# A change to a kernel

A Trainium2 kernel in Tile. Each change is traced through the code before it is run; then its result is given, and at the end why.

## The inputs

From the reference program:

~~~python
D_MODEL = 2048
BATCH = 1
SEQ = 256
DEPTH = 2
GRID_W = 64
CTX_LEN = 256
HEAD_DIM = 128
GDN_HEADS = 8
NA_HEADS = 8
GDN_WIDTH = GDN_HEADS * HEAD_DIM
NA_WIDTH = NA_HEADS * HEAD_DIM
GDN_CONV = 5
GDN_CHUNK = 64
NA_KH = 8
NA_KW = 16
SC_CONV = 3
FFN_HIDDEN = -(-8 * D_MODEL // (3 * 256)) * 256
ROPE_THETA = 10000.0
NORM_EPS = 1e-6
EVEN_SEGS = (GDN_WIDTH, GDN_WIDTH, NA_WIDTH, NA_WIDTH, 2 * GDN_HEADS, 2 * GDN_HEADS, GDN_WIDTH, NA_WIDTH, GDN_WIDTH)
N_CTX_SEGS = 6
kernel_name = 'hybrid_gdn_natten_shortconv_dit'
_drawn_inputs = setup_inputs
def setup_inputs(seed: int = 0) -> dict:
    key = jax.random.key(seed)
    ks = iter(jax.random.split(key, 32))
    n_even, n_odd = (DEPTH + 1) // 2, DEPTH // 2
    f32 = jnp.float32
    d = D_MODEL
    def normal(shape, scale):
        return jax.random.normal(next(ks), shape, f32) * scale
    def gain(shape):
        return 1.0 + normal(shape, 0.02)
    dt = jnp.exp(jax.random.uniform(next(ks), (n_even, 2, GDN_HEADS), f32,
                                    minval=math.log(1e-3), maxval=math.log(1e-1)))
    a_log = jnp.log(jax.random.uniform(next(ks), (n_even, 2, GDN_HEADS), f32, minval=1.0, maxval=16.0))
    mix_w = GDN_WIDTH + NA_WIDTH
    return {
        'x': normal((BATCH, SEQ, d), 1.0),
        'c': normal((BATCH, d), 1.0),
        'ctx': normal((BATCH, CTX_LEN, d), 1.0),
        'c_ctx': normal((d,), 1.0),
        'ada_w': normal((DEPTH, d, 6 * d), 0.5 * d ** -0.5),
        'ada_b': normal((DEPTH, 6 * d), 0.02),
        'norm_mix': gain((DEPTH, d)),
        'norm_ffn': gain((DEPTH, d)),
        'ffn_w_gate': normal((DEPTH, d, FFN_HIDDEN), d ** -0.5),
        'ffn_w_up': normal((DEPTH, d, FFN_HIDDEN), d ** -0.5),
        'ffn_w_down': normal((DEPTH, FFN_HIDDEN, d), FFN_HIDDEN ** -0.5),
        'final_norm': gain((d,)),
        'ev_w_in': normal((n_even, d, sum(EVEN_SEGS)), d ** -0.5),
        'ev_conv': normal((n_even, GDN_CONV, 3 * GDN_WIDTH), GDN_CONV ** -0.5),
        'ev_a_log': a_log,
        'ev_dt_bias': dt + jnp.log(-jnp.expm1(-dt)),
        'ev_gdn_norm': gain((n_even, HEAD_DIM)),
        'ev_rpb': normal((n_even, NA_HEADS, 2 * NA_KH - 1, 2 * NA_KW - 1), 0.1),
        'ev_w_out': normal((n_even, mix_w, d), mix_w ** -0.5),
        'od_w_in': normal((n_odd, d, 3 * d), d ** -0.5),
        'od_conv': normal((n_odd, SC_CONV, d), SC_CONV ** -0.5),
        'od_w_out': normal((n_odd, d, d), d ** -0.5),
    }
def setup_inputs(seed=0):
    import zlib
    import numpy as np
    out = dict(_drawn_inputs(seed))
    spreads = {}
    factors = {'norm_mix': 4.565,
     'norm_ffn': 7.271,
     'final_norm': 2.784,
     'ev_gdn_norm': 8.0,
     'ev_rpb': 8.0}
    for name, (base, spread) in spreads.items():
        noise = np.random.default_rng([zlib.crc32(name.encode()), seed]).standard_normal(out[name].shape)
        drawn = base * np.exp(spread * noise) if base else spread * noise
        out[name] = jnp.asarray(drawn.astype(out[name].dtype))
    for name, factor in factors.items():
        out[name] = (out[name] * factor).astype(out[name].dtype)
    return out
~~~

## The kernel

This version passes the check below. Parts that the changes do not touch are left out, as marked.

~~~python
import math
from contextlib import ExitStack
import numpy as np
import concourse.bass as bass
import concourse.tile as tile
from concourse import mybir
import concourse._compat as _compat
def _warn_once_fixed(msg, *args, **kwargs):
    kwargs.pop("level", None)
_compat.warn_once_per_call_stack = _warn_once_fixed
_compat.log.warn_once_per_call_stack = _warn_once_fixed
try:
    bass.log.warn_once_per_call_stack = _warn_once_fixed
except Exception:
    pass
F32 = mybir.dt.float32
F32R = mybir.dt.float32r
AF = mybir.ActivationFunctionType
OP = mybir.AluOpType
AX = mybir.AxisListType
D = 2048
KT = D // 128
FH = 5632
FK = FH // 128
EPS = 1e-6
HD = 128
RAW = 4
G2 = 4
XDT = 2
CV = 4
GH = 6
YO = (2, 0, 1, 3)
NPT = 1
P_INV = (30, 32, 82, 84)
AB = 6
AHEAD = 6
LAG = 3
LATER = 2
R_QB = 0.6
R_KB = 1.8
R_ZA = 1.5
R_WO = 2.0
NST = 3
TAIL = 2
HEAD = 2
PO = 96
PS0 = 255
PS1 = 160
PS = (PS0, PS1)
RAW2 = 6
SP2 = 4
C_KA, C_VA, C_KB, C_VB, C_AB, C_QA, C_QB, C_ZA = 0, 1024, 2048, 3072, 4096, 4128, 5152, 6176
CO = {}
_o = 0
for _n, _w in [("ident", 128), ("le", 128), ("ge", 128), ("gt", 128), ("lt", 128), ("ones", 128),
               ("cos", 128), ("sin", 128), ("band", 64), ("sel", 2), ("flip", 128), ("fold", 32), ("pick", 15)]:
    CO[_n] = (_o, _w)
    _o += _w
NCST = _o
def shape_constants():
# ... lines 61 to 63 left out
    def put(n, a):
        o, w = CO[n]
        t[:, o:o + w] = a
# ... lines 67 to 70 left out
    put("lt", p < f)
    put("ones", 1.0)
    inv = (np.float32(10000.0) ** (-np.arange(32, dtype=np.float32) / np.float32(32))).astype(np.float32)
    tok = np.arange(256)
# ... lines 75 to 89 left out
def body(tc, x, c, ctx, c_ctx, ada_w, ada_b, norm_mix, norm_ffn, ffn_w_gate, ffn_w_up, ffn_w_down,
# ... lines 91 to 93 left out
    PE, ACT, DVE, POOL, SP = nc.tensor, nc.scalar, nc.vector, nc.gpsimd, nc.sync
    PSUM = bass.MemoryType.PSUM
    Stack = ExitStack
    root = Stack()
    class Rows:
        def __init__(self, p):
            self.p = p
        def tile(self, shape, dtype, **kw):
            n = int(np.prod(shape[1:]))
            m = -(-n // 16) * 16
            if m == n:
                return self.p.tile(shape, dtype, **kw)
            t = self.p.tile([shape[0], m], dtype, **kw)[:, 0:n]
            if len(shape) == 2:
                return t
            names = "abcd"[:len(shape) - 1]
            return t.rearrange(f"p ({' '.join(names)}) -> p {' '.join(names)}", **dict(zip(names, shape[1:])))
    def pool(name, bufs=1, stack=root, **kw):
        if kw.get("space") is not bass.MemoryType.DRAM:
            kw.setdefault("reuse_waits", "tile")
        p = stack.enter_context(tc.tile_pool(name=name, bufs=bufs, **kw))
        return p if "space" in kw else Rows(p)
    cpool = pool("const")
    edge = pool("edge", side="right").p.tile([128, 120], F32, name="edge")
# ... lines 118 to 122 left out
    dram = pool("scratch", space=bass.MemoryType.DRAM)
    def mmt():
        return mm.tile([128, 512], F32, name="mm", tag="mm")
    small = [sm]
    def smt():
        small.append(small.pop(0))
        return small[0].tile([128, 512], F32, name="sm", tag="sm")
    flip = [0]
    def copy(dst, src):
        flip[0] ^= 1
        if flip[0]:
            ACT.activation(dst, src, AF.Copy)
        else:
            DVE.tensor_copy(dst, src)
    def acopy(dst, src):
        ACT.activation(dst, src, AF.Copy)
    def split(hi, lo, src, eng=None):
        ACT.activation(hi, src, AF.Copy)
        (eng or DVE).tensor_tensor(lo, src, hi, op=OP.subtract)
    cs = cpool.tile([128, NCST], F32, name="cs")
    def C(n):
        o, w = CO[n]
        return cs[:, o:o + w]
    ident = C("ident")
    pick = cpool.tile([128, 15], F32R, name="pick")
    ones = C("ones")
    def transpose(dst, src):
        n = src.shape[0]
        return PE.transpose(dst, src, ident[:n, :n])
    cT = cpool.tile([128, 32], F32, name="cT")
    vecT = cpool.tile([128, 112], F32, name="vecT")
    evcT = cpool.tile([128, 120], F32, name="evcT")
    sh0 = cpool.tile([128, KT, 2], F32, name="sh0")
    sc0 = cpool.tile([128, KT, 2], F32, name="sc0")
# ... lines 157 to 160 left out
    for l_, s_ in ((0, 3), (1, 0), (1, 3)):
        shc[l_, s_] = cpool.tile([128, KT], F32, name=f"sh{l_}{s_}")
        scc[l_, s_] = cpool.tile([128, KT], F32, name=f"sc{l_}{s_}")
    gcol[0, 2] = cpool.tile([128, KT], F32, name="g02")
    for l_, s_ in ((0, 2), (0, 5), (1, 2), (1, 5)):
        row_d[l_, s_] = dram.tile([16, 128], F32, name=f"row{l_}{s_}")
    def rstd(pool_, ss, shape, n, mean, tag):
        v = pool_.tile(shape, F32, name=tag + "v", tag=tag + "v", bufs=1)
        s = pool_.tile(shape, F32, name=tag + "s", tag=tag + "s", bufs=1)
        r = pool_.tile(shape, F32, name=tag + "r", tag=tag + "r", bufs=2)
        DVE.tensor_scalar(v, ss, 1.0 / mean, EPS, op0=OP.mult, op1=OP.add)
        ACT.activation(s, v, AF.Sqrt)
        DVE.reciprocal(r, s)
        DVE.tensor_tensor(s, r, r, op=OP.mult)
        DVE.scalar_tensor_tensor(s, s, -0.5, v, op0=OP.mult, op1=OP.mult)
        DVE.scalar_tensor_tensor(r, s, 1.5, r, op0=OP.add, op1=OP.mult)
        return r
    def load_w(segs, k0, nk):
        W = sum(s[2] for s in segs)
        raw = wp["pool"].tile([128, nk, W], F32, name="raw", tag="raw", bufs=wp["raw"])
        o = 0
        for ap, c0, w in segs:
            SP.dma_start(raw[:, :, o:o + w], ap.rearrange("(k p) n -> p k n", p=128)[:, k0:k0 + nk, c0:c0 + w])
            o += w
        return raw.rearrange("p k n -> p (k n)")
    last_lo = [None]
    def split_w(raw, behind=None):
        hi = wp["pool"].tile([128, 1024], F32R, name="whi", tag="whi", bufs=wp["split"])
        lo = wp["pool"].tile([128, 1024], F32R, name="wlo", tag="wlo", bufs=wp["split"])
        with Stack() as order:
            for ins in behind or ():
                order.enter_context(tc.issue_after(ins.ins))
            acopy(hi, raw)
            last_lo[0] = DVE.tensor_tensor(lo, raw, hi, op=OP.subtract).ins
        return hi, lo
    def w_steps(segs, ks, behind=None):
        W = sum(s[2] for s in segs)
        nk = 1024 // W
        for g in range(0, len(ks), nk):
            assert ks[g + nk - 1] == ks[g] + nk - 1
            hi, lo = split_w(load_w(segs, ks[g], nk), behind if g // nk in (2, 3) else None)
            for j in range(nk):
                yield ks[g] + j, hi[:, j * W:(j + 1) * W], lo[:, j * W:(j + 1) * W]
    last_mm = [None]
# ... lines 205 to 217 left out
    def tm_stream(segs, ks, lhs, toks, evac, normed=None):
        head = HEAD if normed else 1
        W = sum(s[2] for s in segs)
        nb = W // 512
        ps = [[None] * nb for _ in toks]
        for i, group in grouped(((k, (hi, lo) + lhs(k)) for k, hi, lo in w_steps(segs, ks, normed)), len(ks), head):
            last = i == len(ks) - 1
            if not last:
                for ti, t in enumerate(toks if group else ()):
                    for g, (hi, lo, lh, ll) in enumerate(group):
                        first = i < head and g == 0
                        a, b = lh(t), ll(t)
                        for n in range(nb):
                            if first:
                                ps[ti][n] = mmt()
                            PE.matmul(ps[ti][n], a, hi[:, n * 512:(n + 1) * 512], start=first, stop=False)
                            PE.matmul(ps[ti][n], a, lo[:, n * 512:(n + 1) * 512], start=False, stop=False)
                        for n in range(nb):
                            last_mm[0] = PE.matmul(ps[ti][n], b, hi[:, n * 512:(n + 1) * 512], start=False, stop=False).ins
            else:
                for ti, t in enumerate(toks):
                    for n in range(nb):
                        for hi, lo, lh, ll in group:
                            c_ = slice(n * 512, (n + 1) * 512)
                            PE.matmul(ps[ti][n], lh(t), hi[:, c_], start=False, stop=False)
                            PE.matmul(ps[ti][n], lh(t), lo[:, c_], start=False, stop=False)
                            PE.matmul(ps[ti][n], ll(t), hi[:, c_], start=False, stop=hi is group[-1][0])
                        evac(ti, n, ps[ti][n])
            yield
    def fm_stream(segs, ks, ws, evac, bank=None):
        nf = sum(s[2] for s in segs) // 128
        ps = [None] * nf
        for i, group in grouped(((k, (k, hi, lo)) for k, hi, lo in w_steps(segs, ks)), len(ks)):
            for f in range(nf):
                if i == 0:
                    ps[f] = (bank or mmt)()
                for g, (k, hi, lo) in enumerate(group):
                    a, b = hi[:, f * 128:(f + 1) * 128], lo[:, f * 128:(f + 1) * 128]
                    if i == 0:
                        PE.matmul(ps[f][:, 0:len(ws) * 256], a, h0[:, 0:len(ws) * 256], start=True, stop=False)
                    for j, (wt, mv) in enumerate(((a, h_hi), (a, h_lo), (b, h_hi))):
                        for n, w in enumerate(ws):
                            if j or i:
                                last_mm[0] = PE.matmul(ps[f][:, n * 256:(n + 1) * 256], wt, mv(w, k), start=False,
                                                       stop=i == len(ks) - 1 and g == len(group) - 1 and j == 2 and w == ws[-1]).ins
                if i == len(ks) - 1:
                    evac(f, ps[f])
            yield
    def ada_done(l, seg, kind, gamma, fs_, p):
        if kind == "sc":
            DVE.scalar_tensor_tensor(scc[l, seg - 1][:, fs_], p, 1.0, gamma[:, fs_], op0=OP.add, op1=OP.mult)
        else:
            DVE.tensor_copy((shc if kind == "sh" else gcol)[l, seg][:, fs_], p)
    closing = []
    def ada_job(pool_, l, seg, kind, gamma=None):
        wr = ada_w[l].rearrange("(k p) n -> p k n", p=128)
        def close(acc, blk):
            fs_ = slice(blk * 8, (blk + 1) * 8)
            at = pool_.tile([128, 32, 32], F32, name="accT", tag="accT", bufs=1)
            ar = pool_.tile([128, 8, 4], F32, name="accR", tag="accR", bufs=1)
            DVE.transpose(at.rearrange("p b r -> p (b r)"), acc)
            for _ in range(LATER):
                yield
            DVE.tensor_reduce(ar.rearrange("p k b -> p (k b)"), at, axis=AX.X, op=OP.add)
            for _ in range(LATER):
                yield
            p = smt()
            for b in range(4):
                PE.matmul(p[b * 32:b * 32 + 32, 0:8], C("fold"), ar[:, :, b], start=True, stop=True)
            if kind == "row":
                gc = pool_.tile([128, 8], F32, name="gcol8", tag="gcol8", bufs=1)
                acopy(gc, p[:, 0:8])
                pc = smt()
                transpose(pc[0:8, 0:128], gc)
                g = pool_.tile([16, 128], F32, name="grow", tag="grow", bufs=1)[0:8]
                acopy(g, pc[0:8, 0:128])
                ACT.dma_start(row_d[l, seg][fs_], g)
            else:
                ada_done(l, seg, kind, gamma, fs_, p[:, 0:8])
        for blk in range(2):
            c0 = seg * D + blk * 1024
            acc = pool_.tile([128, 1024], F32, name="acc", tag="acc", bufs=1)
            POOL.memset(acc, 0.0)
            SP.dma_start(acc[0:1, :], ada_b[l:l + 1, c0:c0 + 1024])
            for k in range(KT):
                raw = pool_.tile([128, 1024], F32, name="araw", tag="araw", bufs=2)
# ... lines 304 to 310 left out
    def ada_close():
        for _ in closing[0]:
            yield
    def ada_mixer(pool_, parts):
        wr = ada_w[0].rearrange("(k p) n -> p k n", p=128)
        blocks = [(seg, kind, gamma, b) for seg, kind, gamma in parts for b in range(4)]
        accs, raws = {}, {}
        def load(i):
            n, k = divmod(i, KT)
            if n >= len(blocks):
                return
            seg, b = blocks[n][0], blocks[n][3]
            c0 = seg * D + b * 512
            if not k:
                acc = accs[n] = pool_.tile([128, 512], F32, name="acc", tag="acc", bufs=2)
                POOL.memset(acc, 0.0)
                SP.dma_start(acc[0:1, :], ada_b[0:1, c0:c0 + 512])
            raws[i] = pool_.tile([128, 512], F32, name="araw", tag="araw", bufs=AB)
            SP.dma_start(raws[i], wr[:, k, c0:c0 + 512])
        def total(i):
            n, k = divmod(i, KT)
            with tc.issue_after(last_lo[0]):
                DVE.scalar_tensor_tensor(accs[n], raws.pop(i), cT[:, k:k + 1], accs[n], op0=OP.mult, op1=OP.add)
        def close(n):
            seg, kind, gamma, b = blocks[n]
            acc = accs.pop(n)
            p = smt()
            for f in range(4):
                PE.matmul(p[:, f:f + 1], acc[:, f * 128:(f + 1) * 128], ones[:, 0:1], start=True, stop=True)
            ada_done(0, seg, kind, gamma, slice(b * 4, b * 4 + 4), p[:, 0:4])
            if kind == "row" and b == 3:
                p = smt()
                transpose(p[0:16, 0:128], gcol[0, seg])
                g = pool_.tile([16, 128], F32, name="grow", tag="araw", bufs=AB)
                DVE.tensor_copy(g, p[0:16, 0:128])
                SP.dma_start(row_d[0, seg], g)
        for i in range(AHEAD):
            load(i)
        N = len(blocks) * KT
        for i in range(N + LAG):
            if i < N:
                total(i)
                load(i + AHEAD)
            if i >= KT + LAG - 1 and (i - LAG + 1) % KT == 0:
                close((i - LAG + 1) // KT - 1)
            yield
    def load_row(l, seg):
        r = rpool.tile([128, D], F32, name="row", tag="row", bufs=1)
        src = row_d[l, seg]
        ACT.dma_start(r, bass.AP(tensor=src.tensor, offset=src.offset, ap=[[0, 128], [1, D]]))
        return r
    class Pump:
        def __init__(self, jobs, steps, total):
            self.it = (s for j in jobs for s in j)
            self.rate = total / max(steps, 1)
            self.due = 0.0
            self.done = False
        def __call__(self, n=1):
            self.due += self.rate * n
            while self.due >= 1.0 and not self.done:
                self.due -= 1.0
                try:
                    next(self.it)
                except StopIteration:
                    self.done = True
        def finish(self):
            for _ in self.it:
                pass
            self.done = True
    later = []
    def defer(f, *args):
        later.append((f, args))
    def flush():
        while later:
            f, args = later.pop(0)
            f(*args)
    plan = []
    steps = [0]
    def drive(stream, pump=None, n=1, every=1, counts=False):
        for i, _ in enumerate(stream):
            steps[0] += counts
            while counts and plan and plan[0][0] <= steps[0]:
                plan.pop(0)[1]()
            if later and i % every == every - 1:
                f, args = later.pop(0)
                f(*args)
            if pump:
                pump(n)
    hlstk, hcstk = Stack(), Stack()
    hlp = pool("h_lat", stack=hlstk)
    hcp = pool("h_ctx", stack=hcstk)
    h0 = hlp.tile([128, 512], F32R, name="h0")
    hs_hi = (hlp.tile([128, KT - 1, 256], F32R, name="hlhi"), hcp.tile([128, KT - 1, 256], F32R, name="hchi"))
    hs_lo = (hlp.tile([128, KT, 256], F32R, name="hllo"), hcp.tile([128, KT, 256], F32R, name="hclo"))
    def h_hi(w, k):
        return hs_hi[w][:, k - 1, :] if k else h0[:, w * 256:(w + 1) * 256]
    def h_lo(w, k):
        return hs_lo[w][:, k, :]
    gdp = pool("gd", bufs=2, stack=hlstk, space=PSUM)
    def gdt():
        return gdp.tile([128, 512], F32, name="gd", tag="gd")
    st = Stack()
    sp = pool("start", stack=st, side="right")
    crow = sp.tile([32, 128], F32, name="crow")
    SP.dma_start(crow[0:16, :], c.rearrange("o (k p) -> (o k) p", p=128))
    SP.dma_start(crow[16:32, :], c_ctx.rearrange("(k p) -> k p", p=128))
    SP.dma_start(cs[:, 0:128], cst[:, 0:128])
    csil = sp.tile([32, 128], F32, name="csil")
# ... lines 419 to 422 left out
    cT2 = sp.tile([128, KT, 32], F32, name="cT2")
    POOL.memset(cT2, 0.0)
    DVE.tensor_copy(cT2[:, :, 0:2], p[:, 0:32].rearrange("p (w k) -> p k w", w=2))
    xn = sp.tile([128, 4, D], F32, name="xn")
    vrow = sp.tile([112, 128], F32, name="vrow")
    erow = sp.tile([120, 128], F32, name="erow")
# ... lines 429 to 431 left out
    brow = sp.tile([32, 128], F32, name="brow")
    bT = sp.tile([128, 32], F32, name="bT")
# ... lines 434 to 439 left out
    wv = ev_w_in[0]
    ks = list(range(KT))
    def lhsh(k):
        return (lambda t: h_hi(t // 2, k)[:, (t % 2) * 128:(t % 2) * 128 + 128],
                lambda t: h_lo(t // 2, k)[:, (t % 2) * 128:(t % 2) * 128 + 128])
    def start_block(b):
        pr = smt()
        for g in range(0, KT, 4):
            raw = sp.tile([128, 4, 2, 256], F32, name="araw0", tag="araw0", bufs=4)
            for s in range(2):
                SP.dma_start(raw[:, :, s, :], adr[:, g:g + 4, s, b * 256:(b + 1) * 256])
            for j in range(4):
                PE.matmul(pr[32 * j:32 * j + 32, :], cT2[:, g + j, :], raw[:, j].rearrange("p s n -> p (s n)"),
                          start=g == 0, stop=g == KT - 4)
        return pr
    def start_tokens(b, pr, beside):
        mrow = sp.tile([128, 512], F32, name="mrow", tag="mrow", bufs=2)
# ... lines 457 to 470 left out
        for k in range(2 * b, 2 * b + 2):
# ... lines 472 to 474 left out
            for w in range(2):
                m = sp.tile([128, 256], F32, name="modt", tag="modt", bufs=4)
# ... lines 477 to 480 left out
    def token_stats():
# ... lines 482 to 484 left out
        ss = sp.tile([128, 4], F32, name="ss")
        junk = sp.tile([128, D], F32, name="junk")
# ... lines 487 to 501 left out
    alog = epool.tile([128, 16], F32, name="alog")
    dtb = epool.tile([128, 16], F32, name="dtb")
    gnb = epool.tile([128, 128], F32, name="gnb")
    scale = HD ** -0.5
    kd = dram.tile([128, 4, 8, 128], F32, name="kd")
    vd_ = dram.tile([128, 4, 8, 128], F32, name="vd_")
    kTd = dram.tile([128, 2, 8, 256], F32, name="kTd")
    qTd = dram.tile([128, 8, 256], F32, name="qTd")
    cosT, sinT = C("cos"), C("sin")
    def hslice(d_, t0, n, q):
        return d_[:, t0:t0 + n, q * 4:q * 4 + 4, :].rearrange("p t h e -> p t (h e)")
    def conv_silu(x_, seqs, ft):
        o = kvp.tile([128, 512], F32, name="cv", tag="cv", bufs=CV)[:, 0:seqs * 256]
        ov = o.rearrange("p (s t) -> p s t", s=seqs)
        xv = x_.rearrange("p (s t) -> p s t", s=seqs)
        def tap(i):
            return evcT[:, i * 24 + ft:i * 24 + ft + 1]
# ... lines 519 to 525 left out
    def head_evac(n, q, c0, done, sums):
        st_ = {}
        def f(i_, p):
            st_[i_] = kvp.tile([128, 512], F32, name="hst", tag="hst", bufs=6)[:, 0:n * 128]
            copy(st_[i_], p[:, 0:n * 128])
            if i_ < 3:
                return
            out_t = gw.tile([128, 4, 4, 128], F32, name="hq", tag="xdT", bufs=XDT)
            ss = kvp.tile([128, 4, 4], F32, name="hss", tag="hss", bufs=2) if sums else None
            cvs = {}
            def front(i):
                cvs[i] = conv_silu(st_[i], n // 2, c0 + q * 4 + i)
            def back(i):
                pt = smt()
                for t in range(n):
                    ins = transpose(pt[:, t * 128:(t + 1) * 128], cvs[i][:, t * 128:(t + 1) * 128])
                    if not t:
                        tc.keep_in_program_order(ins)
                acopy(out_t[:, 0:n, i, :], pt[:, 0:n * 128].rearrange("p (t e) -> p t e", t=n))
                if sums:
                    sq = kvp.tile([128, 128], F32, name="sq", tag="sq", bufs=1)
                    for t in range(n):
                        ACT.activation(sq, out_t[:, t, i, :], AF.Square, accum_out=ss[:, t, i:i + 1])
            for g_, i in ((front, 0), (front, 1), (front, 2), (back, 0), (front, 3), (back, 1), (None, 0), (back, 2), (back, 3)):
                if g_:
                    defer(g_, i)
                else:
                    defer(lambda: None)
            defer(done, out_t, ss)
        return f
    def normalise(xt, n, rs_):
        for t in range(n):
# ... lines 558 to 560 left out
            if t < 2:
# ... lines 562 to 564 left out
                r = kvp.tile([128, 2, 4, 64], F32, name="rope", tag="rope", bufs=1)
# ... lines 566 to 571 left out
    def to_features(dst, src, pst):
        for g in range(2):
            pt = pst()
            for i in range(2):
                for t in range(2):
                    transpose(pt[:, i * 256 + t * 128:i * 256 + (t + 1) * 128], src[:, t, g * 2 + i, :])
            copy(dst[:, g * 2:g * 2 + 2, :], pt.rearrange("p (i e) -> p i e", i=2))
    def ka_evac(q):
        def done(kt, ss):
            normalise(kt, 4, rstd(kvp, ss, [128, 4, 4], 16, 1.0, "rk"))
            SP.dma_start(hslice(kd, 0, 4, q), kt.rearrange("p t h e -> p t (h e)"))
        return head_evac(4, q, 0, done, True)
    def va_evac(q):
        def done(vt, ss):
            SP.dma_start(hslice(vd_, 0, 4, q), vt.rearrange("p t h e -> p t (h e)"))
        return head_evac(4, q, 8, done, False)
    def qa_evac(q):
        def done(qt, ss):
            rq = rstd(kvp, ss[:, 0:2], [128, 2, 4], 8, 1.0, "rq")
            DVE.tensor_scalar(rq, rq, scale, None, op0=OP.mult)
            normalise(qt, 2, rq)
            for g in range(2):
                qf = kvp.tile([128, 2, 256], F32, name="qf", tag="cv", bufs=CV)
                pt = smt()
                for i in range(2):
                    for t in range(2):
                        transpose(pt[:, i * 256 + t * 128:i * 256 + (t + 1) * 128], qt[:, t, g * 2 + i, :])
                copy(qf, pt.rearrange("p (i e) -> p i e", i=2))
                SP.dma_start(qTd[:, q * 4 + g * 2:q * 4 + g * 2 + 2, :], qf)
        return head_evac(2, q, 16, done, True)
    sums = start_block(0)
    token_stats()
    ka = [ka_evac(q) for q in range(2)]
    s0 = fm_stream([(wv, C_KA, 512)], ks, [0, 1], ka[0])
    s1 = fm_stream([(wv, C_KA + 512, 256)], ks, [0, 1], ka[1], gdt)
    def in_turn(*streams):
        while True:
            for s_ in streams:
                next(s_)
                yield
    both = in_turn(s0, s1)
    for b in range(8):
        start_tokens(b, sums, both if b else iter(()))
        if b < 7:
            sums = start_block(b + 1)
    st.close()
    rstk = Stack()
    adap = pool("ada", stack=rstk, side="right")
    gw = pool("gdn", stack=rstk, side="right")
    kvs = Stack()
    kvp = pool("kv", stack=kvs, side="right")
    ACT.dma_start(gnb, ev_gdn_norm[0:1, :].to_broadcast([128, 128]))
    ACT.dma_start(alog, ev_a_log.rearrange("o d h -> o (d h)").to_broadcast([128, 16]))
# ... lines 625 to 627 left out
    pump = Pump([ada_mixer(adap, [(2, "row", None), (3, "sh", None), (4, "sc", g_ffn[0])])], 1, 1)
    drive(fm_stream([(wv, C_KA + 768, 256)], ks, [0, 1], lambda f, p: ka[1](f + 2, p)), every=2)
    abstk = Stack()
    abp = pool("ab", stack=abstk)
    abr = gw.tile([128, KT, 32], F32, name="abr", tag="m2", bufs=G2)
    abw = gw.tile([128, KT, 64], F32R, name="abw", tag="ktok", bufs=1)
    ACT.dma_start(abr, wv.rearrange("(k p) n -> p k n", p=128)[:, :, C_AB:C_AB + 32])
    split(abw[:, :, 0:32], abw[:, :, 32:64], abr)
    pw = smt()
    for w in range(2):
        o = pw[:, w * 256:(w + 1) * 256]
        for k in ks:
            if k:
                PE.matmul(o[0:32], abw[:, k, 0:32], h_lo(w, k), start=False, stop=False)
            PE.matmul(o[0:64], abw[:, k, :], h_hi(w, k), start=k == 0, stop=k == KT - 1)
            if not k:
                PE.matmul(o[0:32], abw[:, k, 0:32], h_lo(w, k), start=False, stop=False)
    abs_ = gw.tile([64, 512], F32, name="abs", tag="m2", bufs=G2)
    acopy(abs_, pw[0:64, :])
    pab = smt()
    for t in range(4):
        PE.matmul(pab[:, t * 32:(t + 1) * 32], abs_[:, t * 128:(t + 1) * 128], C("fold")[0:64, :], start=True, stop=True)
    gsh = [128, 2, 4, 8]
    g_t = epool.tile(gsh, F32, name="g_t")
    beta = epool.tile(gsh, F32, name="beta")
    eg = epool.tile([128, 3, 2, 4, 8], F32, name="eg")
    negegc = epool.tile(gsh, F32, name="negegc")
    brest = epool.tile(gsh, F32, name="brest")
    epool.tile([128, 48], F32, name="pad_e")
    def gates():
        w = abp
        ab = w.tile([128, 4, 2, 2, 8], F32, name="ab")
        DVE.tensor_copy(ab, pab[:, 0:128].rearrange("p (t s d h) -> p t s d h", t=4, s=2, d=2))
        av = w.tile(gsh, F32, name="av")
        u = w.tile(gsh, F32, name="gu")
        z = w.tile(gsh, F32, name="gz")
        t2 = w.tile(gsh, F32, name="gt2")
        ea = w.tile([128, 16], F32, name="ea")
# ... lines 666 to 700 left out
    state = gw.tile([128, 2, 8, 128], F32, name="state")
    def g4(name, tag, bufs=1):
        return gw.tile([128, 1024], F32, name=name, tag=tag, bufs=bufs)
    def g2(name, bufs=G2):
        return gw.tile([128, 4, 128], F32, name=name, tag="m2", bufs=bufs)
    def decay(d, tt, q):
        gm = g2("gm")
        DVE.tensor_tensor(gm, C(("gt", "lt")[d])[:, None, :].to_broadcast([128, 4, 128]),
                          g_t[:, d, tt, q * 4:q * 4 + 4, None].to_broadcast([128, 4, 128]), op=OP.mult)
        pD = gdt()
        for i in range(4):
            PE.matmul(pD[:, i * 128:(i + 1) * 128], gm[:, i, :], C(("le", "ge")[d]), start=True, stop=True)
        em = g2("em")
        ACT.activation(em, pD.rearrange("p (i e) -> p i e", i=4), AF.Exp)
        return em
    def load_tok(tag, d_, t0, q):
        t = g4(tag, tag).rearrange("p (t h e) -> p t h e", t=2, h=4)
        SP.dma_start(t.rearrange("p t h e -> p t (h e)"), hslice(d_, t0, 2, q))
        return t
    def load_feat(tag, src, pool_=None, bufs=1):
        t = (pool_ or gw).tile([128, 1024], F32, name=tag, tag=tag, bufs=bufs).rearrange("p (h t) -> p h t", h=4)
        SP.dma_start(t, src)
        return t
    def chunk_matrices(seq):
        t0 = 2 * seq
        n64 = gw.tile([128, 16, 64], F32, name="n64", tag="n64", bufs=1)
        n32 = gw.tile([128, 16, 32], F32, name="n32", tag="n32", bufs=1)
        dgs = g4("dgs", "diag").rearrange("p (n c) -> p n c", n=32)
        for q in range(2):
# ... lines 730 to 733 left out
            if not seq:
                qT = load_feat("qT", qTd[:, q * 4:q * 4 + 4, :], lg, 1)
                ATs.append(lg.tile([128, 16, 128], F32, name="AT", tag="AT", bufs=2))
            for ti in range(2):
                tok = slice(ti * 128, ti * 128 + 128)
                nt = gw.tile([128, 2, 4, 128], F32, name="nt", tag="lsol", bufs=1)
# ... lines 740 to 767 left out
        nd64 = dram.tile([128, 16, 64], F32, name="nd64", tag="nd64", bufs=2)
        nd32 = dram.tile([128, 16, 32], F32, name="nd32", tag="nd32", bufs=2)
        SP.dma_start(nd64, n64)
        SP.dma_start(nd32, n32)
        dl = dram.tile([4, 32, 32, 32], F32, name="dl", tag="dl", bufs=2)
# ... lines 773 to 788 left out
        dz = dram.tile([2, 4, 2, 2, 8, 1024], F32, name="dz", tag="dz", bufs=2)
# ... lines 790 to 794 left out
    def load_offdiag(parts):
        n64 = gw.tile([128, 16, 64], F32, name="n64", tag="n64", bufs=1)
        n32 = gw.tile([128, 16, 32], F32, name="n32", tag="n32", bufs=1)
        SP.dma_start(n64, parts[0])
        SP.dma_start(n32, parts[1])
        return n64, n32
    def load_diag(dz, q):
        xd = g4("xd", "kT" if q else "diag").rearrange("p (n c) -> p n c", n=16)
        xdT = gw.tile([128, 16, 128], F32, name="xdT", tag="xdT", bufs=XDT)
        POOL.memset(xd, 0.0)
        POOL.memset(xdT, 0.0)
        for b in range(4):
            s_ = slice(b * 32, b * 32 + 32)
            c_ = slice((b % 2) * 32, (b % 2) * 32 + 32)
            for v, m_ in ((0, xd[s_, :, c_]), (1, xdT[s_, :, s_])):
                SP.dma_start(m_, dz[v, b, q].rearrange("d t (r c) -> r (d t) c", r=32))
        return xd, xdT
    def inverses(off, diag, q):
        n64, n32 = (t[:, q * 8:q * 8 + 8, :] for t in off)
        xd, xdT = diag
        for w, nn in ((32, n32), (64, n64)):
            pairs = [(d, 2 * pr + d, 2 * pr + 1 - d) for d in range(2) for pr in range(64 // w)]
            def blk(b):
                return slice(b * w, (b + 1) * w)
            def xc(b):
                return slice((b * w) % 64, (b * w) % 64 + w)
            Y = g2("Y").rearrange("p i e -> p (i e)")[:, 0:8 * w].rearrange("p (n c) -> p n c", n=8)
# ... lines 822 to 847 left out
    def scan(q, seq, xdT, AT=None, qT=None, kT=None, o_t=None):
        hs = [q * 4 + i for i in range(4)]
        if kT is None:
            kT = load_feat("kT", kTd[:, seq, q * 4:q * 4 + 4, :])
        ktok = load_tok("ktok", kd, 2 * seq, q)
        vtok = load_tok("vtok", vd_, 2 * seq, q)
        visited = set()
        for step in range(2):
            for d in range(2):
# ... lines 857 to 861 left out
                if not zero:
# ... lines 863 to 865 left out
                    R = g2("R")
# ... lines 867 to 918 left out
    lgs = Stack()
# ... lines 920 to 923 left out
    def latent_quad(q, xdT, AT):
        qT = load_feat("qT", qTd[:, q * 4:q * 4 + 4, :], lg, 1)
        kT = load_feat("kT", kTd[:, 0, q * 4:q * 4 + 4, :])
        o_t = lgo.tile([128, 2, 4, 128], F32, name="o_t", tag="o_t", bufs=2)
        scan(q, 0, xdT, AT, qT, kT, o_t)
        return o_t
    def latent_out(q, o_t):
        sso = gw.tile([128, 2, 4], F32, name="sso", tag="sso", bufs=1)
# ... lines 932 to 940 left out
        for g in range(2):
            pt = gdt()
            for i in range(2):
                for t in range(2):
                    transpose(pt[:, i * 256 + t * 128:i * 256 + (t + 1) * 128], o_t[:, t, g * 2 + i, :])
            split(yhi[q][:, g * 2:g * 2 + 2, :], ylo[q][:, g * 2:g * 2 + 2, :], pt.rearrange("p (i e) -> p i e", i=2))
    xdTs = []
    off = load_offdiag(parts)
    diag = [load_diag(parts[2], q) for q in range(2)]
    def first_inverse():
        xdTs.append(inverses(off, diag[0], 0))
    def second_inverse():
        nonlocal parts, off, diag
        xdTs.append(inverses(off, diag[1], 1))
        parts = chunk_matrices(0)
        for q in range(2):
            scan(q, 1, xdTs[q])
        xdTs.clear()
        off = load_offdiag(parts)
        diag = [load_diag(parts[2], q) for q in range(2)]
    def latents():
        xdTs.append(inverses(off, diag[1], 1))
        o_ts.extend(latent_quad(q, xdTs[q], ATs[q]) for q in range(2))
    o_ts = []
    plan += [(P_INV[0], first_inverse), (P_INV[1], second_inverse), (P_INV[2], first_inverse), (P_INV[3], latents)]
    kb_d = dram.tile([128, 8, 512], F32, name="kb_d")
    vb_d = dram.tile([128, 4, 1024], F32, name="vb_d")
    qb_d = dram.tile([128, 8, 256], F32, name="qb_d")
    def stage(dst, n, by=None):
        def f(i, *p):
            st_ = nsp.tile([128, 512], F32, name="nst", tag="nst", bufs=NST)[:, 0:n]
            if by is None:
                copy(st_, p[-1][:, 0:n])
            else:
                ACT.activation(st_, p[-1][:, 0:n], AF.Copy, scale=by)
            SP.dma_start(dst(i), st_)
        return f
    for q in range(2):
        drive(fm_stream([(wv, C_QB + q * 512, 512)], ks, [0], stage(lambda f: qb_d[:, q * 4 + f, :], 256, scale)), pump, R_QB, counts=True)
    for q in range(2):
        drive(fm_stream([(wv, C_KB + q * 512, 512)], ks, [0, 1], stage(lambda f: kb_d[:, q * 4 + f, :], 512)), pump, R_KB, counts=True)
        drive(tm_stream([(wv, C_VB + q * 512, 512)], ks, lhsh, [0, 1, 2, 3],
                        stage(lambda t: vb_d[:, t, q * 512:(q + 1) * 512], 512)), pump, R_KB, counts=True)
    lga.close()
    yp = pool("y", stack=lgs, side="right")
    gw.tile([128, 48], F32, name="pad_g")
    yhi, ylo = [], []
    for g in range(3):
        for l_, n_, tag in ((yhi, "yhi", "diag"), (ylo, "ylo", "lsol")):
            l_.append(gw.tile([128, 4, 256], F32R, name=n_, tag=tag, bufs=1) if g == 2 else
                      yp.tile([128, 4, 256], F32R, name=f"{n_}{g}"))
    hcstk.close()
    nastk = Stack()
    nap = pool("na", stack=nastk)
    yp = pool("y_na", stack=lgs, side="right")
    for l_, n_ in ((yhi, "yhi3"), (ylo, "ylo3")):
        l_.append(yp.tile([128, 4, 256], F32R, name=n_))
    bandf = C("band")
    turn = [0]
    def nat(h):
        turn[0] ^= 1
        return gdt() if h >= GH and turn[0] else smt()
    def na_scores(h):
        kb = nap.tile([128, 512], F32, name="kb", tag="kb", bufs=2)
        qb = nap.tile([128, 256], F32, name="qb", tag="qb", bufs=2)
        bq = nap.tile([128, 6, 64], F32, name="bq", tag="bq", bufs=3)
# ... lines 1007 to 1014 left out
        for t in range(2):
            p = nat(h)
            PE.matmul(p, qb[:, t * 128:(t + 1) * 128], kb, start=True, stop=False)
            PE.matmul(p[:, 0:256], C("flip"), bq[:, 2 - 2 * t:6 - 2 * t, :].rearrange("p s c -> p (s c)"),
                      start=False, stop=True)
            s = nap.tile([128, 512], F32, name="s", tag="s", bufs=4)
            m = nap.tile([128, 1], F32, name="m", tag="m", bufs=4)
            DVE.tensor_reduce(m, p, axis=AX.X, op=OP.max, negate=True)
            l = nap.tile([128, 1], F32, name="l", tag="l", bufs=4)
            ACT.activation(s, p, AF.Exp, bias=m, accum_out=l)
            DVE.reciprocal(l, l)
            DVE.tensor_scalar(s, s, l, None, op0=OP.mult)
            out_.append(s)
        return out_
    def na_values(h, ss):
        vb = nap.tile([128, 4, 128], F32, name="vb", tag="vb", bufs=2)
        SP.dma_start(vb, vb_d[:, :, h * 128:(h + 1) * 128])
        PT = nap.tile([128, 4, 256], F32, name="PT", tag="PT", bufs=NPT)
# ... lines 1033 to 1038 left out
        for j in range(4):
            PE.matmul(po[:, 0:256], vb[:, j, :], PT[:, j, :], start=j == 0, stop=j == 3)
        split(yhi[2 + h // 4][:, h % 4, :], ylo[2 + h // 4][:, h % 4, :], po[:, 0:256])
    zts, zq = [], {}
    def za_evac(ti, n, p):
        if n:
            o = nsp.tile([128, 512], F32, name="zst", tag="nst", bufs=NST)
        else:
            if not ti:
                zts.append(gw.tile([128, 2, 512], F32, name="zst", tag="n64", bufs=1))
            o = zts[0][:, ti, :]
        zq[ti, n] = o
        ACT.activation(o, p, AF.Silu)
        ov = o.rearrange("p (h e) -> p h e", h=4)
        DVE.tensor_tensor(ov, ov, gnb[:, None, :].to_broadcast([128, 4, 128]), op=OP.mult)
# ... lines 1054 to 1067 left out
    xs = rpool.tile([128, 2, D], F32, name="xs")
    rpool.tile([128, 80], F32, name="pad_r")
    ssx = rpool.tile([128, 2, 4], F32, name="ssx")
    ss2 = rpool.tile([128, 2], F32, name="ss2")
    jk = rpool.tile([128, 512], F32, name="jk")
    sqt = rpool.tile([128, 1], F32, name="sqt")
    def resid_evac(row, c0, gain=None):
        if c0:
            ACT.activation(sqt, ssx[:, 1, 1:2], AF.Sqrt)
        def f(ti, n, p):
            col = slice(c0 + n * 512, c0 + (n + 1) * 512)
            v = xs[:, ti, col]
            tmp = rpool.tile([128, 512], F32, name="rtmp", tag="rtmp", bufs=2)
            DVE.tensor_tensor(tmp, p, row[:, col], op=OP.mult)
            DVE.tensor_tensor(v, tmp, v, op=OP.add)
            ACT.activation(jk, v, AF.Square, accum_out=ssx[:, ti, col.start // 512:col.start // 512 + 1])
            if gain is not None:
                DVE.tensor_tensor(v, v, gain[:, col], op=OP.mult)
        return f
    def norm_row(t):
        DVE.tensor_reduce(ss2[:, t:t + 1], ssx[:, t, :], axis=AX.X, op=OP.add)
        return rstd(rpool, ss2[:, t:t + 1], [128, 1], 1, D, f"nx{t}")
    def norm_h(hi, lo, sc_, sh_):
# ... lines 1091 to 1093 left out
        for n in range(4):
            ks_ = slice(n * 4, n * 4 + 4)
            for t in range(2):
                if not n:
                    r[t] = norm_row(t)
                xt_ = pool_.tile([128, 512], F32, name="xc", tag="xc", bufs=4)
# ... lines 1100 to 1103 left out
                m = pool_.tile([128, 4, 128], F32, name="modt", tag="modt", bufs=2)
# ... lines 1105 to 1115 left out
    def split_on_the_fly(pool_, src):
        def f(k):
            hi = pool_.tile([128, 256], F32R, name="ahi", tag="ahi", bufs=3)
            lo = pool_.tile([128, 256], F32R, name="alo", tag="alo", bufs=3)
            s = src(k)
            if len(s.shape) == 3:
                split(hi.rearrange("p (t e) -> p t e", t=2), lo.rearrange("p (t e) -> p t e", t=2), s)
            else:
                split(hi, lo, s)
            return lambda t: hi[:, t * 128:(t + 1) * 128], lambda t: lo[:, t * 128:(t + 1) * 128]
        return f
    def lhso(k):
        g, i = k // 4, k % 4
        return lambda t: yhi[g][:, i, t * 128:(t + 1) * 128], lambda t: ylo[g][:, i, t * 128:(t + 1) * 128]
    KO = [k for g in YO for k in range(g * 4, g * 4 + 4)]
    row = []
    def late_loads():
        for t in range(2):
            ACT.dma_start(xs[:, t, :], x[0, t * 128:(t + 1) * 128, :])
        row.append(load_row(0, 2))
    def late_evac(c0):
        f = []
        def g(*a):
            if not f:
                f.append(resid_evac(row[0], c0))
            f[0](*a)
        return g
# ... lines 1143 to 1150 left out
    def ffn(l, jobs_fn, n_jobs):
        fs = Stack()
        hp = pool(f"ffn_h{l}", stack=fs)
        hi = hp.tile([128, KT, 256], F32R, name="fhi", tag="fhi", bufs=1)
        lo = hp.tile([128, KT, 256], F32R, name="flo")
        normed = norm_h(hi, lo, scc[l, 3], shc[l, 3])
        ap_ = pool(f"ffn_a{l}", stack=fs)
        ap_.tile([128, 80], F32, name="pad_a")
# ... lines 1159 to 1161 left out
        prodT = pp.tile([128, FK, 256], F32, name="prodT")
        def lhs(k):
            return lambda t: hi[:, k, t * 128:(t + 1) * 128], lambda t: lo[:, k, t * 128:(t + 1) * 128]
        def finish(prod, w, c0):
            for f in range(0, w // 128, 2):
                p = smt()
                for kk in range(2):
                    for t in range(2):
                        transpose(p[:, kk * 256 + t * 128:kk * 256 + (t + 1) * 128],
                                  prod[:, t, (f + kk) * 128:(f + kk + 1) * 128])
                acopy(prodT[:, c0 // 128 + f:c0 // 128 + f + 2, :], p.rearrange("p (k t) -> p k t", k=2))
        for c0 in range(0, 5120, 1024):
            sg = pp.tile([128, 2, 1024], F32, name="sg", tag="sg", bufs=1)
            def ge(ti, n, p):
                ACT.activation(sg[:, ti, n * 512:(n + 1) * 512], p, AF.Silu)
            def ue(ti, n, p):
                v = sg[:, ti, n * 512:(n + 1) * 512]
                DVE.tensor_tensor(v, p, v, op=OP.mult)
# ... lines 1180 to 1182 left out
        sg = pp.tile([128, 2, 1024], F32, name="sg", tag="sg", bufs=1)
        def le(ti, n, p):
            v = sg[:, ti, 0:512]
            if n == 0:
                ACT.activation(v, p, AF.Silu)
            else:
                DVE.tensor_tensor(v, p, v, op=OP.mult)
# ... lines 1190 to 1194 left out
        if l:
            fn = hp.tile([128, D], F32, name="fn", tag="fhi", bufs=1)
# ... lines 1197 to 1205 left out
    dhi = dp.tile([128, KT, 256], F32R, name="dhi")
    dlo = dp.tile([128, KT, 256], F32R, name="dlo")
    zhi = dp.tile([128, KT, 256], F32R, name="zhi")
    zlo = dp.tile([128, KT, 256], F32R, name="zlo")
    up = [dp.tile([128, 384], F32, name=f"upad{i}")[:, 0:258] for i in range(2)]
# ... lines 1211 to 1215 left out
    def lhs1(k):
        return lambda t: dhi[:, k, t * 128:(t + 1) * 128], lambda t: dlo[:, k, t * 128:(t + 1) * 128]
    ow = vecT[:, 64:112]
    for half in range(2):
        c0 = half * 1024
        u_t = dp.tile([128, 2, 1024], F32, name="u_t", tag="u_t", bufs=1)
        b_t = dp.tile([128, 2, 1024], F32, name="b_t", tag="b_t", bufs=1)
        def ce(ti, n, p):
            acopy(u_t[:, ti, n * 512:(n + 1) * 512], p)
        def ve(ti, n, p):
            v = u_t[:, ti, n * 512:(n + 1) * 512]
            DVE.tensor_tensor(v, p, v, op=OP.mult)
        def be(ti, n, p):
            acopy(b_t[:, ti, n * 512:(n + 1) * 512], p)
# ... lines 1230 to 1232 left out
        for f in range(8):
# ... lines 1234 to 1240 left out
            cv = dp.tile([128, 256], F32, name="ocv", tag="ocv", bufs=2)
# ... lines 1242 to 1248 left out
    def lhsz(k):
        return lambda t: zhi[:, k, t * 128:(t + 1) * 128], lambda t: zlo[:, k, t * 128:(t + 1) * 128]
# ... lines 1251 to 1266 left out
_INS = ['x', 'c', 'ctx', 'c_ctx', 'ada_w', 'ada_b', 'norm_mix', 'norm_ffn', 'ffn_w_gate', 'ffn_w_up',
        'ffn_w_down', 'final_norm', 'ev_w_in', 'ev_conv', 'ev_a_log', 'ev_dt_bias', 'ev_gdn_norm', 'ev_rpb',
        'ev_w_out', 'od_w_in', 'od_conv', 'od_w_out']
def kernel(**inputs):
# ... lines 1271 to 1274 left out
    def give(name, a):
        a = np.ascontiguousarray(a)
        arrays[f"in_{name}_dram"] = a
        args.append(nc.dram_tensor(f"in_{name}_dram", a.shape, mybir.dt.from_np(a.dtype), kind="ExternalInput").ap())
# ... lines 1279 to 1281 left out
    args.append(nc.dram_tensor("out_0_dram", (1, 256, D), F32, kind="ExternalOutput").ap())
# ... lines 1283 to 1287 left out
~~~

## The check

Each version is built for the chip and then run in the instruction-level simulator with its race detector on. The run must end, and the outputs must be finite and agree with the reference within bounds. A version can fail by a data race, a semaphore race, a deadlock, NaN or inf, wrong values, a read of memory that it has not written, or a refusal by the build. The simulator fills memory that was never written with NaN and refuses most reads of bytes that still belong to an earlier tile. Tile gives a tile its slot at its first write; tiles of one tag take their slots in the order in which the code first writes them, while other ready work may be reordered; a deadlock over slots is found when the kernel is built.

## Change 1, to the kernel above

~~~diff
--- before.py
+++ after.py
@@ -31,6 +31,7 @@
 GH = 6
 YO = (2, 0, 1, 3)
 NPT = 1
+KH = 2
 P_INV = (30, 32, 82, 84)
 AB = 6
 AHEAD = 6
@@ -253,13 +254,10 @@
                     ps[f] = (bank or mmt)()
                 for g, (k, hi, lo) in enumerate(group):
                     a, b = hi[:, f * 128:(f + 1) * 128], lo[:, f * 128:(f + 1) * 128]
-                    if i == 0:
-                        PE.matmul(ps[f][:, 0:len(ws) * 256], a, h0[:, 0:len(ws) * 256], start=True, stop=False)
-                    for j, (wt, mv) in enumerate(((a, h_hi), (a, h_lo), (b, h_hi))):
-                        for n, w in enumerate(ws):
-                            if j or i:
-                                last_mm[0] = PE.matmul(ps[f][:, n * 256:(n + 1) * 256], wt, mv(w, k), start=False,
-                                                       stop=i == len(ks) - 1 and g == len(group) - 1 and j == 2 and w == ws[-1]).ins
+                    for j, (wt, mv) in enumerate(((a, 0), (a, 1), (b, 0))):
+                        o = ps[f][:, 0:len(ws) * 256].rearrange("p (w t) -> p w t", w=len(ws))
+                        last_mm[0] = PE.matmul(o, wt, h_(slice(0, len(ws)), mv, k), start=i == 0 and g == 0 and j == 0,
+                                               stop=i == len(ks) - 1 and g == len(group) - 1 and j == 2).ins
                 if i == len(ks) - 1:
                     evac(f, ps[f])
             yield
@@ -396,16 +394,15 @@
                 f(*args)
             if pump:
                 pump(n)
-    hlstk, hcstk = Stack(), Stack()
-    hlp = pool("h_lat", stack=hlstk)
-    hcp = pool("h_ctx", stack=hcstk)
-    h0 = hlp.tile([128, 512], F32R, name="h0")
-    hs_hi = (hlp.tile([128, KT - 1, 256], F32R, name="hlhi"), hcp.tile([128, KT - 1, 256], F32R, name="hchi"))
-    hs_lo = (hlp.tile([128, KT, 256], F32R, name="hllo"), hcp.tile([128, KT, 256], F32R, name="hclo"))
+    hlstk, hbstk = Stack(), Stack()
+    hA = pool("h", stack=hlstk).tile([128, 2, 2, KH, 256], F32R, name="hA")
+    hB = [pool("h_rest", stack=hbstk).tile([128, 2, 2, KT - KH, 256], F32R, name="hB")]
+    def h_(w, s, k):
+        return hA[:, w, s, k, :] if k < KH else hB[0][:, w, s, k - KH, :]
     def h_hi(w, k):
-        return hs_hi[w][:, k - 1, :] if k else h0[:, w * 256:(w + 1) * 256]
+        return h_(w, 0, k)
     def h_lo(w, k):
-        return hs_lo[w][:, k, :]
+        return h_(w, 1, k)
     gdp = pool("gd", bufs=2, stack=hlstk, space=PSUM)
     def gdt():
         return gdp.tile([128, 512], F32, name="gd", tag="gd")
@@ -627,6 +624,8 @@
     drive(s1)
     pump = Pump([ada_mixer(adap, [(2, "row", None), (3, "sh", None), (4, "sc", g_ffn[0])])], 1, 1)
     drive(fm_stream([(wv, C_KA + 768, 256)], ks, [0, 1], lambda f, p: ka[1](f + 2, p)), every=2)
+    h_d = dram.tile([128, 2, KT - KH, 256], F32, name="h_d")
+    SP.dma_start(h_d, hB[0][:, 0].bitcast(F32))
     abstk = Stack()
     abp = pool("ab", stack=abstk)
     abr = gw.tile([128, KT, 32], F32, name="abr", tag="m2", bufs=G2)
@@ -634,14 +633,13 @@
     ACT.dma_start(abr, wv.rearrange("(k p) n -> p k n", p=128)[:, :, C_AB:C_AB + 32])
     split(abw[:, :, 0:32], abw[:, :, 32:64], abr)
     pw = smt()
-    for w in range(2):
-        o = pw[:, w * 256:(w + 1) * 256]
-        for k in ks:
-            if k:
-                PE.matmul(o[0:32], abw[:, k, 0:32], h_lo(w, k), start=False, stop=False)
-            PE.matmul(o[0:64], abw[:, k, :], h_hi(w, k), start=k == 0, stop=k == KT - 1)
-            if not k:
-                PE.matmul(o[0:32], abw[:, k, 0:32], h_lo(w, k), start=False, stop=False)
+    pwv = pw.rearrange("p (w t) -> p w t", w=2)
+    for k in ks:
+        if k:
+            PE.matmul(pwv[0:32], abw[:, k, 0:32], h_(slice(0, 2), 1, k), start=False, stop=False)
+        PE.matmul(pwv[0:64], abw[:, k, :], h_(slice(0, 2), 0, k), start=k == 0, stop=k == KT - 1)
+        if not k:
+            PE.matmul(pwv[0:32], abw[:, k, 0:32], h_(slice(0, 2), 1, k), start=False, stop=False)
     abs_ = gw.tile([64, 512], F32, name="abs", tag="m2", bufs=G2)
     acopy(abs_, pw[0:64, :])
     pab = smt()
@@ -989,12 +987,14 @@
         for l_, n_, tag in ((yhi, "yhi", "diag"), (ylo, "ylo", "lsol")):
             l_.append(gw.tile([128, 4, 256], F32R, name=n_, tag=tag, bufs=1) if g == 2 else
                       yp.tile([128, 4, 256], F32R, name=f"{n_}{g}"))
-    hcstk.close()
+    hbstk.close()
+    hB[0] = pool("h_back", stack=hlstk).tile([128, 1, 2, KT - KH, 256], F32R, name="hC")
+    for k in range(0, KT - KH, 2):
+        POOL.dma_start(hB[0][:, 0, :, k:k + 2, :], h_d[:, :, k:k + 2, :])
     nastk = Stack()
     nap = pool("na", stack=nastk)
-    yp = pool("y_na", stack=lgs, side="right")
-    for l_, n_ in ((yhi, "yhi3"), (ylo, "ylo3")):
-        l_.append(yp.tile([128, 4, 256], F32R, name=n_))
+    yhi.append(gw.tile([128, 4, 256], F32R, name="yhi3", tag="ktok", bufs=1))
+    ylo.append(pool("y_na", stack=lgs, side="right").tile([128, 4, 256], F32R, name="ylo3"))
     bandf = C("band")
     turn = [0]
     def nat(h):
~~~

### Trace

1. The hunks, in order.
- `KH = 2` is added.
- `fm_stream`: the `h0` opening matmul goes; each product is one matmul over all windows, output `ps[f]` viewed `p w t`, moving operand `h_(slice(0, len(ws)), mv, k)`.
- `h0`, `hs_hi`, `hs_lo` become `hA` [128,2,2,2,256] in pool `h` and `hB` [128,2,2,14,256] in `h_rest`, both F32R.
- New DRAM tile `h_d` [128,2,14,256] F32, filled by `SP.dma_start` from `hB[0][:, 0].bitcast(F32)`.
- The `pw` group: both windows in one matmul through `pwv`.
- `hbstk.close()`, new tile `hC` in `h_back`, seven POOL DMAs from `h_d`; `yhi3` moves to `gw` tag `ktok`, `ylo3` stays in `y_na`.

2. Indexing of `h_`. Does every (w, s, k) have one home? k=0,1 give `hA[:, w, s, k]`; k=2 gives `hB` index 0, k=9 index 7, k=15 index 13, the last of 14. `h_hi` and `h_lo` go through `h_`, so writer and readers agree. The writes in `start_tokens` are left out; the diff does not touch them. The printed `for k in range(2 * b, 2 * b + 2)` and `for w in range(2)` with b=0..7 span all 16 k and both windows. `Rows.tile` pads nothing: 2048, 14336 and 7168 elements are multiples of 16.

3. `fm_stream` accumulation. Is each bank opened exactly once? At i=0, f=0: j=0 has `start=True` on columns 0:512 (ws=[0,1]), all 128 partitions; j=1, j=2 accumulate. Middle trips have `start=False`. At i=15 the last g with j=2 stops, then `evac`. The Trainium skill page "PSUM — Partial Sum Buffer" states that the first-flag matmul clears the written bits of the bank and later ones add where the bit is set; here the opening matmul covers every column the group uses. `grouped` is left out; the old code issued `start=True` for each g at i=0, the new one only for g=0, which is right for any group size. For ws=[0] the slice gives shape [128,1,256] against `o` [128,1,256].

4. Operand legality. The moving operand is [128,2,256], 512 elements, one bank of output. The window step is 2·2·256 = 1024 elements in `hA` and 2·14·256 = 7168 in `hB`. The Trainium skill page "SBUF — State Buffer" gives failure at a step of 32768, and warns about later steps that leave the row; 7168 lies inside the 14336-element row. Partitions come from dim 0. Output view `pwv` is contiguous, w stride 256.

5. The `pw` group. k=0: hi matmul on `pwv[0:64]` with `start=True` (quadrants 0,1, all 512 columns), then lo on `pwv[0:32]` adds. k=7: lo, then hi. k=15: lo, then hi with stop. One opening instead of two, sums equal to the old ones per window. `acopy(abs_, pw[0:64, :])` reads only partitions the hi matmul wrote.

6. The spill. Is window 0 complete when `SP.dma_start(h_d, ...)` reads it? It is traced after the `for b in range(8)` loop, so all writes to `hB` precede it and Tile draws the read-after-write edge on the tile; `bitcast` keeps tensor and bytes. F32 to F32 needs no cast, so SP is a legal issuer. `hB[:, 0]` is 7168 contiguous elements per partition, 28672 bytes, matching `h_d`. For its data it waits only on writes from the start phase, which depend on earlier-traced work alone.

7. The reload. The destination is F32R; the Trainium skill page "DMA: Bandwidth & Descriptors" states that a float32r destination always casts and that casting belongs to GpSimd, which is the engine used. k=0,2,…,12 write `[:, 0, :, k:k+2, :]`; the last covers 12:14, so all 14 slices are written for s=0,1. Each transfer is 128·2 runs of 512 elements, a few hundred descriptors. Both sides are [128,2,2,256]. `h_d` is a pool tile, so the POOL DMAs are ordered behind the SP write by Tile's dependency, not by queue order.

8. Value of the low half. Does the cast change it? `hi` and `lo` were written into F32R tiles, so they already hold float32r values, and the round trip moves them through F32 without loss. A second rounding of such values reproduces them.

9. Readers after the swap. `hC` has only w=0. `h_` reads `hB[0]` at trace time, and the `lhsh` lambdas call it late. `lhsh` with t=0,1 gives w=0; t=2,3 gives w=1. The streams with `[0, 1]` and `[0, 1, 2, 3]` are driven to the end before `hbstk.close()`. `za_evac` uses `zts[0][:, ti, :]` of size 2, so two tokens. The za stream call is left out; the old code closed `hcstk` at the same line, which released the window-1 tiles there too. Reads for k<2 use `hA`, still open on `hlstk`.

10. Reuse of the bytes. `hC` opens where `hB` lay; with `reuse_waits="tile"` its first write waits on the release of `hB`, which includes the last matmul readers and the spill DMA. Pool order: `h_rest` opens after `h`, as `h_ctx` did after `h_lat`; `abstk` nests as before. `h_back` sits on `hlstk` above `gd` (PSUM) and below `nap`, which had to close before `hlstk` already.

11. Space per partition. Before: 2048 + 2·15360 + 2·16384 = 65536 bytes. After: 8192 + 57344 = 65536. After the close, old: 2048+15360+16384 = 33792 plus `y_na` 8192 = 41984. New: 8192 + 28672 = 36864 plus `y_na` 4096 = 40960. The total shrinks by 1024. Tag `ktok` is sized by `g4` at 4096 bytes, and `yhi3` is 4·256·4 = 4096, no growth.

12. Tag `ktok`, bufs=1: can `yhi3` deadlock? Sequence: `abw`, the `load_tok("ktok", ...)` tiles, then `yhi3`, first written in `na_values` at h=4 (`yhi[2 + h // 4]`). If a `scan` came after that write, its tile would wait for `yhi3`, whose readers need `latent_out`. Counted steps: two QB streams, then KB and VB twice, six streams over 16 k, yielding per trip, about 96 steps. `P_INV[3]` = 84 ≤ 96, so `latents` is traced before `lga.close()`. The exact yields of `grouped` are left out, but `last = i == len(ks) - 1` shows i running to 15. `lga.close()` and `yhi[2]` on tag `diag`, written at h=0, fit that count. `yhi3` therefore waits for the last scan's `ktok` release; that scan depends only on earlier-traced work. `latent_out` takes `sso` and `gdt()` in its printed lines, not `ktok`. `yhi3` is the last tile of the tag and is read by `lhso` with g=3.

13. Weighing. No printed line shows a fault. The riskiest new access is the read of `hC` by the za matmuls, closed by the loop `for k in range(0, KT - KH, 2)`, which writes all of it before any reader; next is `yhi3` on `ktok`, closed by `P_INV[3]` = 84. The remaining doubt lies with the builder's treatment of 3-D F32R moving operands and pool order. The version is expected to pass.

Verdict before the run: it passes the check (chance of passing: 71 in 100).

### Result

The version passed the check. It also gave the right result on a Trainium2 chip.

## Why change 1 passed

A near version read memory that it had not written, or went out of bounds:

~~~text
RuntimeError: Attempt to read data for sbuf tensor hs2_6764 (id: 822) accessed memory that's potentially conflicting with
  - hs_97 (line 105, 
~~~

From that version to this one (the hunks that bear on the fault; 2 others are left out):

~~~diff
--- before.py
+++ after.py
@@ -32,4 +32,5 @@
 YO = (2, 0, 1, 3)
 NPT = 1
+KH = 2
 P_INV = (30, 32, 82, 84)
 AB = 6
@@ -394,10 +395,13 @@
             if pump:
                 pump(n)
-    hstk, hlstk = Stack(), Stack()
-    hs = pool("h", stack=hstk).tile([128, 2, 2, KT, 256], F32R, name="hs")
+    hlstk, hbstk = Stack(), Stack()
+    hA = pool("h", stack=hlstk).tile([128, 2, 2, KH, 256], F32R, name="hA")
+    hB = [pool("h_rest", stack=hbstk).tile([128, 2, 2, KT - KH, 256], F32R, name="hB")]
+    def h_(w, s, k):
+        return hA[:, w, s, k, :] if k < KH else hB[0][:, w, s, k - KH, :]
     def h_hi(w, k):
-        return hs[:, w, 0, k, :]
+        return h_(w, 0, k)
     def h_lo(w, k):
-        return hs[:, w, 1, k, :]
+        return h_(w, 1, k)
     gdp = pool("gd", bufs=2, stack=hlstk, space=PSUM)
     def gdt():
@@ -621,4 +625,6 @@
     pump = Pump([ada_mixer(adap, [(2, "row", None), (3, "sh", None), (4, "sc", g_ffn[0])])], 1, 1)
     drive(fm_stream([(wv, C_KA + 768, 256)], ks, [0, 1], lambda f, p: ka[1](f + 2, p)), every=2)
+    h_d = dram.tile([128, 2, KT - KH, 256], F32, name="h_d")
+    SP.dma_start(h_d, hB[0][:, 0].bitcast(F32))
     abstk = Stack()
     abp = pool("ab", stack=abstk)
@@ -982,13 +988,12 @@
             l_.append(gw.tile([128, 4, 256], F32R, name=n_, tag=tag, bufs=1) if g == 2 else
                       yp.tile([128, 4, 256], F32R, name=f"{n_}{g}"))
-    hstk.close()
-    hs = pool("h2", stack=hlstk).tile([128, 2 * KT * 256 + 128], F32R, name="hs2")
-    acopy(hs[:, 2 * KT * 256:], ones)
-    hs = hs[:, 0:2 * KT * 256].rearrange("p (w s k t) -> p w s k t", w=1, s=2, k=KT)
+    hbstk.close()
+    hB[0] = pool("h_back", stack=hlstk).tile([128, 1, 2, KT - KH, 256], F32R, name="hC")
+    for k in range(0, KT - KH, 2):
+        POOL.dma_start(hB[0][:, 0, :, k:k + 2, :], h_d[:, :, k:k + 2, :])
     nastk = Stack()
     nap = pool("na", stack=nastk)
-    yp = pool("y_na", stack=lgs, side="right")
-    for l_, n_ in ((yhi, "yhi3"), (ylo, "ylo3")):
-        l_.append(yp.tile([128, 4, 256], F32R, name=n_))
+    yhi.append(gw.tile([128, 4, 256], F32R, name="yhi3", tag="ktok", bufs=1))
+    ylo.append(pool("y_na", stack=lgs, side="right").tile([128, 4, 256], F32R, name="ylo3"))
     bandf = C("band")
     turn = [0]
~~~

The weak place is the hand-over of the window-0 activations when the large pool closes. The deciding rule comes from the check and its message: the simulator refuses most reads of a tile where it was not written under its own name.

The near version ran `hstk.close()` and opened `hs2` with 2·16·256 + 128 = 8320 elements. It wrote only the last 128, by `acopy(hs[:, 2 * KT * 256:], ones)`, and viewed the first 8192 as window 0. Those bytes still belonged to `hs`, hence "hs2_6764 ... potentially conflicting with hs_97". The message does not name the reader; it is likely a matmul taking `h_hi` or `h_lo` through `lhsh`. The near version on a chip: not run.

The passing version keeps those readers and gives every slice a writer. For k = 0, 1, `hA` stays open on `hlstk`. For k = 2 to 15, `SP.dma_start(h_d, hB[0][:, 0].bitcast(F32))` saves 7168 elements per partition. After `hbstk.close()`, `for k in range(0, KT - KH, 2)` issues seven DMAs that write all 14 slices of `hC`, high and low.

The Trainium skill page "DMA: Bandwidth & Descriptors" says a float32r destination always casts and that only GpSimd casts, which `POOL.dma_start` respects.

The trace in hindsight. Step 7 decided it: seven DMAs cover all 14 slices of `hC`, with step 6 supplying `h_d`; step 13 named that read as the riskiest, the likely counterpart of the read the near version failed. Resting on left-out lines or a guess: step 8 (how these tiles were written), step 9 (the za stream uses window 0 only), step 10 ("`hC` opens where `hB` lay"), step 12 (96 steps, no later `ktok` tile). The build and simulator run settle pool order, the `ktok` slot and the reads after the swap. The chip run shows that the three-dimensional F32R moving operands and the casting reload give right values; where `hC` lies stays unshown.

To carry over. When a change closes a pool early and carries part of its data into a new tile, list every slice read after the close and find the instruction that writes it under the new tile's name; a write to a spare corner of the tile does not count.
